# A change to a kernel

A Trainium2 kernel in raw Bass for eight cores. Each change is traced through the code before it is run; then its result is given, and at the end why.

## The inputs

From the reference program:

~~~python
D_MODEL = 1024
BATCH = 8
SEQ = 4096
DEPTH = 4
N_MIXERS = 3
N_META = 16
NORM_EPS = 1e-6
FOX_HEADS = 16
FOX_HEAD_DIM = D_MODEL // FOX_HEADS
FOX_Q_BLOCK = 128
FOX_IN = 4 * D_MODEL + FOX_HEADS
GLA_HEADS = 4
GLA_DK = D_MODEL // 2 // GLA_HEADS
GLA_DV = D_MODEL // GLA_HEADS
GLA_GATE_RANK = 16
GLA_GATE_NORMALIZER = 16.0
GLA_CHUNK = 64
GLA_QK = GLA_HEADS * GLA_DK
GLA_V = GLA_HEADS * GLA_DV
GLA_IN = 2 * GLA_QK + 2 * GLA_V + GLA_GATE_RANK
GDN_HEADS = 8
GDN_DK = 128
GDN_DV = 128
GDN_CONV = 4
GDN_CHUNK = 64
GDN_CONV_DIM = 2 * GDN_HEADS * GDN_DK + GDN_HEADS * GDN_DV
GDN_IN = GDN_CONV_DIM + GDN_HEADS * GDN_DV + 2 * GDN_HEADS
D_FF = ((-(-8 * D_MODEL // 3) + 255) // 256) * 256
N_FOX = (DEPTH + 2) // 3
N_GLA = (DEPTH + 1) // 3
N_GDN = DEPTH // 3
def setup_inputs(seed: int = 0) -> dict:
    key = jax.random.key(seed)
    ks = jax.random.split(key, 24)
    def nrm(k, shape, fan_in):
        return jax.random.normal(k, shape, jnp.float32) * (fan_in ** -0.5)
    def gain(k, shape):
        return 1.0 + 0.02 * jax.random.normal(k, shape, jnp.float32)
    dt = jnp.exp(jax.random.uniform(ks[20], (N_GDN, GDN_HEADS), jnp.float32, np.log(1e-3), np.log(1e-1)))
    return {
        "x": jax.random.normal(ks[0], (BATCH, SEQ, D_MODEL), jnp.float32),
        "meta_tokens": jax.random.normal(ks[1], (N_META, D_MODEL), jnp.float32),
        "norm_mix": gain(ks[2], (DEPTH, D_MODEL)),
        "norm_ffn": gain(ks[3], (DEPTH, D_MODEL)),
        "w_gate_up": nrm(ks[4], (DEPTH, D_MODEL, 2 * D_FF), D_MODEL),
        "w_down": nrm(ks[5], (DEPTH, D_FF, D_MODEL), D_FF),
        "fox_w_in": nrm(ks[6], (N_FOX, D_MODEL, FOX_IN), D_MODEL),
        "fox_b_f": 2.0 + 0.5 * jax.random.normal(ks[7], (N_FOX, FOX_HEADS), jnp.float32),
        "fox_q_gain": gain(ks[8], (N_FOX, FOX_HEAD_DIM)),
        "fox_k_gain": gain(ks[9], (N_FOX, FOX_HEAD_DIM)),
        "fox_w_out": nrm(ks[10], (N_FOX, D_MODEL, D_MODEL), D_MODEL),
        "gla_w_in": nrm(ks[11], (N_GLA, D_MODEL, GLA_IN), D_MODEL),
        "gla_w_alpha2": nrm(ks[12], (N_GLA, GLA_GATE_RANK, GLA_QK), GLA_GATE_RANK),
        "gla_b_alpha": 0.1 * jax.random.normal(ks[13], (N_GLA, GLA_QK), jnp.float32),
        "gla_o_gain": gain(ks[14], (N_GLA, GLA_DV)),
        "gla_w_out": nrm(ks[15], (N_GLA, GLA_V, D_MODEL), GLA_V),
        "gdn_w_in": nrm(ks[16], (N_GDN, D_MODEL, GDN_IN), D_MODEL),
        "gdn_conv_w": nrm(ks[17], (N_GDN, GDN_CONV, 1, GDN_CONV_DIM), GDN_CONV),
        "gdn_a_log": jnp.log(jax.random.uniform(ks[18], (N_GDN, GDN_HEADS), jnp.float32, 1.0, 16.0)),
        "gdn_dt_bias": dt + jnp.log(-jnp.expm1(-dt)),
        "gdn_o_gain": gain(ks[19], (N_GDN, GDN_DV)),
        "gdn_w_out": nrm(ks[21], (N_GDN, GDN_HEADS * GDN_DV, D_MODEL), GDN_HEADS * GDN_DV),
    }
~~~

## The kernel

This version passes the check below. Parts that the changes do not touch are left out, as marked.

~~~python
import contextlib
import numpy as np
import concourse.bass as bass
import concourse.mybir as mybir
from concourse.bass_utils import run_bass_kernel_spmd
F32 = mybir.dt.float32
BF16 = mybir.dt.bfloat16
AF = mybir.ActivationFunctionType
ALU = mybir.AluOpType
AX = mybir.AxisListType
ASETS = {AF.Exp: "lnexp", AF.Ln: "lnexp", AF.Silu: "silu", AF.Sigmoid: "sigmoid", AF.Sqrt: "sqrt"}
T = 4224
NT = 33
D = 1024
DFF = 2816
NFC = 22
EPS = 1e-6
GROUPS = [(g * 4, 4) for g in range(8)] + [(32, 1)]
ENGS = ("tensor", "vector", "scalar", "gpsimd", "sync")
ARENA_WORDS = 53000
SLOTA_WORDS = 8 * 2 * 2816 // 2
WINDOW = {"tensor": 192, "vector": 48, "scalar": 48, "gpsimd": 32, "sync": 40}
class Buf:
    __slots__ = ("name", "lastw", "readers", "sem", "excl")
    def __init__(self, name, sem, lastw):
# ... lines 26 to 28 left out
        self.sem = sem
        self.excl = False
class Op:
    __slots__ = ("eng", "fn", "deps", "odeps", "signal", "semkey", "val", "isdma", "cost", "aset")
    def __init__(self, eng, fn, deps, odeps, semkey, isdma, cost, aset):
        self.eng = eng
# ... lines 35 to 41 left out
        self.cost = cost
# ... lines 43 to 62 left out
class Prog:
# ... lines 64 to 69 left out
    def newsem(self, kind):
        if self.free_sems[kind]:
            return self.free_sems[kind].pop()
        self.nsem += 1
        return "%s%03d" % (kind, self.nsem)
    def buf(self, name, dma=False):
        kind = "w" if dma == "sw" else "d"
        return Buf(name, self.newsem(kind) if dma else None, self.cur_barrier)
    def add(self, eng, fn, reads=(), writes=(), dsem=None, cost=100.0, aset=None):
        reads = _bufs(reads)
        writes = _bufs(writes)
# ... lines 81 to 91 left out
        isdma = dsem is not None
        semkey = dsem if isdma else eng
# ... lines 94 to 97 left out
        self.ops.append(Op(eng, fn, deps, odeps, semkey, isdma, cost, aset))
# ... lines 99 to 240 left out
class MK:
# ... lines 242 to 245 left out
        self.dbg = dbg
        self.stop = stop
        self.nc = bass.Bass("TRN2", target_bir_lowering=False)
        self.P = Prog(self.nc)
        self.live = []
        self.extra_live = []
        self.slotA_live = False
        self.off = 0
    def din(self, name, shape, dt=F32):
        return self.nc.dram_tensor(name, list(shape), dt, kind="ExternalInput").ap()
    def dscr(self, name, shape, dt):
        return self.nc.dram_tensor(name, list(shape), dt, kind="Internal").ap()
    def mark(self):
        return (self.off, len(self.live))
    def release(self, m):
        for b in self.live[m[1]:]:
            if b.sem is not None:
                self.P.free_sems[b.sem[0]].append(b.sem)
        del self.live[m[1]:]
        self.off = m[0]
    def tile(self, p, shape, dt, name="t", dma=False):
        n = int(np.prod(shape))
        words = n if dt == F32 else (n + 1) // 2
        off = self.off
        self.off += words
        lim = ARENA_WORDS - (SLOTA_WORDS if self.slotA_live else 0)
        assert self.off <= lim, ("SBUF arena overflow", name, self.off, lim)
        ap = self.SB[0:p, off:off + words]
        if dt != F32:
            ap = ap.bitcast(dt)[:, 0:n]
        if len(shape) == 2:
            ap = ap.rearrange("p (a b) -> p a b", a=shape[0])
        elif len(shape) == 3:
            ap = ap.rearrange("p (a b c) -> p a b c", a=shape[0], b=shape[1])
        b = self.P.buf(name, dma)
        self.live.append(b)
        return Tl(ap, b)
    def slot_tile(self, shape, name):
# ... lines 284 to 286 left out
        off = ARENA_WORDS - SLOTA_WORDS
# ... lines 288 to 292 left out
    def slot_free(self, tl):
        self.extra_live.remove(tl.b)
        self.P.free_sems["w"].append(tl.b.sem)
        self.slotA_live = False
    def barrier(self):
        P = self.P
        d = self.dummy
        idx = P.add("gpsimd", lambda e: e.memset(d.ap[:, 0:1], 0.0), [], list(self.live) + list(self.extra_live), cost=1000.0)
        P.cur_barrier = idx
    def mm(self, out, lhsT, rhs, start, stop, reads, writes):
        n = _fs(rhs)
        c = max(n / 2.0, 60.0) * (2.0 if rhs.dtype == F32 else 1.0) + 4.0
        self.P.add("tensor", lambda e: e.matmul(out, lhsT=lhsT, rhs=rhs, start=start, stop=stop), reads, writes, cost=c)
    def tr(self, out, in_, ident, reads, writes):
        self.P.add("tensor", lambda e: e.transpose(out=out, in_=in_, identity=ident), reads, writes, cost=90.0)
    def act(self, out, in_, func, reads, writes, scale=1.0, bias=None, accum=None):
        kw = {}
        if bias is not None:
            kw["bias"] = bias
        if accum is not None:
            kw["accum_out"] = accum
        c = _fs(in_) / 1.2 + (370.0 if accum is not None else 180.0)
        self.P.add("scalar", lambda e: e.activation(out=out, in_=in_, func=func, scale=scale, **kw), reads, writes, cost=c,
                   aset=ASETS.get(func))
    def _vc(self, eng, ap):
        return _fs(ap) / 0.96 + 150.0 if eng == "vector" else _fs(ap) / 0.45 + 150.0
    def tt(self, out, in0, in1, op, reads, writes, eng="vector"):
        self.P.add(eng, lambda e: e.tensor_tensor(out=out, in0=in0, in1=in1, op=op), reads, writes, cost=self._vc(eng, out))
    def ts(self, out, in0, s1, op0, reads, writes, s2=None, op1=None, eng="vector", accum=None):
        kw = {}
        if op1 is not None:
            kw["op1"] = op1
        if accum is not None:
            kw["accum_out"] = accum
        self.P.add(eng, lambda e: e.tensor_scalar(out=out, in0=in0, scalar1=s1, scalar2=s2, op0=op0, **kw), reads, writes,
                   cost=self._vc(eng, out))
    def stt(self, out, in0, scalar, in1, op0, op1, reads, writes, eng="vector"):
        self.P.add(eng, lambda e: e.scalar_tensor_tensor(out=out, in0=in0, scalar=scalar, in1=in1, op0=op0, op1=op1), reads, writes,
                   cost=self._vc(eng, out))
    def cp(self, out, in_, reads, writes, eng="vector"):
        self.P.add(eng, lambda e: e.tensor_copy(out=out, in_=in_), reads, writes, cost=self._vc(eng, out))
    def recip(self, out, in_, reads, writes):
        self.P.add("vector", lambda e: e.reciprocal(out=out, in_=in_), reads, writes, cost=self._vc("vector", out))
    def memset(self, ap, val, writes, eng="gpsimd"):
        self.P.add(eng, lambda e: e.memset(ap, val), [], writes, cost=self._vc(eng, ap))
    def ld(self, tl, dst, src, eng="sync", extra_reads=(), **kw):
        c = 2000.0 + _nb(dst) / 0.12
        self.P.add(eng, lambda e: e.dma_start(out=dst, in_=src, **kw), list(extra_reads), [tl], dsem=tl.b.sem, cost=c)
    def st(self, dst, tl, src, eng="sync", **kw):
        c = 2000.0 + _nb(src) / 0.12
        self.P.add(eng, lambda e: e.dma_start(out=dst, in_=src, **kw), [tl], [], dsem=tl.b.sem, cost=c)
    def stD(self, dst, tl, src, dbuf, eng="sync"):
        c = 2000.0 + _nb(src) / 0.12
        self.P.add(eng, lambda e: e.dma_start(out=dst, in_=src), [tl], [dbuf], dsem=tl.b.sem, cost=c)
    def ldw(self, tl, dst, src):
        c = 3000.0 + _nb(src) / 0.12
        self.P.add("gpsimd", lambda e: e.dma_start(out=dst, in_=src, max_dma_last_dim=4096), [], [tl], dsem=tl.b.sem, cost=c)
    def bank(self, i, n=1):
        return self.PS[:, 512 * i:512 * (i + n)]
    def bankb(self, i):
        return self.PS[:, 512 * i:512 * (i + 1)].bitcast(BF16)
    def build(self):
        nc = self.nc
        m = self
        m.h0 = m.din("h0", [T, D])
        m.consts = m.din("consts", [6, 128, 128])
        m.norm_mix = m.din("norm_mix_t", [4, 128, 8])
        m.norm_ffn = m.din("norm_ffn_t", [4, 128, 8])
# ... lines 361 to 367 left out
        m.gla_w_in = m.din("gla_w_in", [1, D, 3088])
        m.gla_w_alpha2 = m.din("gla_w_alpha2", [1, 16, 512])
        m.gla_ba = m.din("gla_ba", [1, 128, 4])
        m.gla_og = m.din("gla_og", [1, 64, D])
        m.gla_w_out = m.din("gla_w_out", [1, D, D])
        m.gdn_w_in = m.din("gdn_w_in", [1, D, 4112])
        m.gdn_cw = m.din("gdn_cw", [1, 128, 24, 4])
        m.gdn_alog = m.din("gdn_alog", [1, 16, 1])
        m.gdn_dtb = m.din("gdn_dtb", [1, 16, 1])
        m.gdn_og = m.din("gdn_og", [1, 128, D])
        m.gdn_w_out = m.din("gdn_w_out", [1, D, D])
# ... lines 379 to 396 stand in the diff
        m.QE = m.dscr("QE", [8, 128, T], BF16)
        m.TOKD = m.dscr("TOKD", [NT, 128, 32], F32)
        m.KE = m.dscr("KE", [8, 128, T], BF16)
        m.BD = m.dscr("BD", [8, T], F32)
        m.EBD = m.dscr("EBD", [8, T], F32)
        m.ebd = m.P.buf("ebd")
        with contextlib.ExitStack() as st:
            m.SB = st.enter_context(nc.sbuf_tensor("arena", [128, ARENA_WORDS], F32))
            m.PS = st.enter_context(nc.psum_tensor("psum", [128, 4096], F32))
            m.pb = [m.P.buf("bank%d" % i) for i in range(8)]
            for b_ in m.pb:
                b_.excl = True
            m.live.extend(m.pb)
            m.dummy = m.tile(128, [2], F32, "dummy")
            cf = m.tile(128, [6, 128], F32, "cf", dma=True)
            m.ld(cf, cf.ap, m.consts.rearrange("c p f -> p c f"))
            cb = m.tile(128, [6, 128], BF16, "cb")
            m.cp(cb.ap, cf.ap, [cf], [cb])
            m.cf, m.cb = cf, cb
            m.identb = cb.ap[:, 0, :]
            m.Ub = cb.ap[:, 1, :]
            m.BDb = cb.ap[:, 5, :]
# ... lines 419 to 424 left out
            for l in layers:
                kind, j = l % 3, l // 3
# ... lines 427 to 441 left out
                last = (l == layers[-1])
# ... lines 443 to 445 left out
            m.barrier()
# ... lines 447 to 454 left out
        m.act(junk.ap, hT.ap, AF.Square, [hT], [junk, ss], accum=ss.ap[:, 0:1])
        m.act(ss.ap[:, 1:2], ss.ap[:, 0:1], AF.Sqrt, [ss], [ss], scale=1.0 / D, bias=EPS)
        m.recip(ss.ap[:, 2:3], ss.ap[:, 1:2], [ss], [ss])
        m.act(y.ap, hT.ap, AF.Copy, [hT, ss], [y], scale=ss.ap[:, 2:3])
# ... lines 459 to 477 left out
    def prologue(self, l0=0):
        m = self
        mk = m.mark()
        w = m.norm_work(4)
        hs = [m.tile(128, [D], F32, "h", dma=True) for _ in range(3)]
        for i in range(NT + 1):
            if i < NT:
                t = i
                hT = hs[t % 3]
                m.ld(hT, hT.ap, m.h0[t * 128:(t + 1) * 128, :])
                m.st(m.H[t * 128:(t + 1) * 128, :], hT, hT.ap)
                m.norm_a(t, hT, w)
            if i - 1 >= 0:
                m.norm_b(i - 1, m.gmix.ap[:, l0, :], w)
        m.barrier()
        m.release(mk)
    def store_out(self, t, hT):
        m = self
        if t == 0:
            m.st(m.out[0:112, :], hT, hT.ap[16:128, :])
        elif t == NT - 1:
            m.st(m.out[(NT - 1) * 128 - 16:(NT - 1) * 128, :], hT, hT.ap[0:16, :])
        else:
            m.st(m.out[t * 128 - 16:t * 128 + 112, :], hT, hT.ap)
    def c1(self, w_out, gain, gate, l):
        m = self
        mk = m.mark()
        W = m.tile(128, [8, D], BF16, "wout", dma="sw")
        for kc in range(8):
            m.ldw(W, W.ap[:, kc, :], w_out[kc * 128:(kc + 1) * 128, :])
        m.Wgu = m.slot_tile([8, 2 * DFF], "wgu")
        for kc in range(8):
# ... lines 510 to 527 stand in the diff
                m.tr(pT[:, c, :], om.ap[:, c * 128:(c + 1) * 128], m.identb, [om, m.cb], [m.pb[pbk]])
            oT = omT[t % 3]
# ... lines 530 to 540 stand in the diff
            m.norm_a(t, hT, w)
        for i in range(NT + 2):
            if i < NT:
                s1(i)
            if 0 <= i - 1 < NT:
                s2(i - 1)
            if 0 <= i - 2 < NT:
                m.norm_b(i - 2, gain, w)
        m.barrier()
        m.release(mk)
    def c2a(self, l):
        m = self
        W = m.Wgu
        m.mkd = m.mark()
        m.Wd = m.tile(128, [NFC, D], BF16, "wd", dma="sw")
        for fc in range(NFC):
            m.ldw(m.Wd, m.Wd.ap[:, fc, :], m.w_down[l, fc * 128:(fc + 1) * 128, :])
        mk = m.mark()
        ytgs = [m.tile(128, [4, 8, 128], BF16, "ytg", dma=True) for _ in range(2)]
# ... lines 560 to 562 left out
        for gi, (t0, nt) in enumerate(GROUPS):
            GW = nt * 128
            ytg = ytgs[gi % 2]
# ... lines 566 to 581 left out
        m.barrier()
        m.release(mk)
        m.slot_free(m.Wgu)
    def c2b(self, l, gain, last):
        m = self
        mk = m.mkd
        W = m.Wd
# ... lines 589 to 591 left out
        tiles = []
        for gi, (t0, nt) in enumerate(GROUPS):
            for ti in range(nt):
                tiles.append((gi, t0, nt, ti))
        def s2(k):
            gi, t0, nt, ti = tiles[k]
            GW = nt * 128
            ag = ags[gi % 2]
            if ti == 0:
                m.ld(ag, ag.ap[:, :, 0:GW], m.ACTT[:, :, t0 * 128:t0 * 128 + GW].rearrange("f p t -> p f t"))
            t = t0 + ti
            hT = hs[k % 3]
            m.ld(hT, hT.ap, m.H[t * 128:(t + 1) * 128, :])
            b0 = 2 * (k % 2)
            for nh in range(2):
                for fc in range(NFC):
                    m.mm(m.bank(b0 + nh), lhsT=ag.ap[:, fc, ti * 128:(ti + 1) * 128], rhs=W.ap[:, fc, nh * 512:(nh + 1) * 512],
                         start=(fc == 0), stop=(fc == NFC - 1), reads=[ag, W], writes=[m.pb[b0 + nh]])
            m.tt(hT.ap, hT.ap, m.bank(b0, 2), ALU.add, [hT, m.pb[b0], m.pb[b0 + 1]], [hT])
            if last:
                m.store_out(t, hT)
                if m.dbg:
                    m.st(m.H[t * 128:(t + 1) * 128, :], hT, hT.ap)
            else:
                m.st(m.H[t * 128:(t + 1) * 128, :], hT, hT.ap)
                m.norm_a(t, hT, w)
        for i in range(NT + 1):
            if i < NT:
                s2(i)
            if not last and 0 <= i - 1 < NT:
                m.norm_b(i - 1, gain, w)
        m.barrier()
        m.release(mk)
# ... lines 625 to 638 stand in the diff
            hT = hs[t % 3]
            if src is not None:
                m.ld(hT, hT.ap, src[t * 128:(t + 1) * 128, :])
            else:
                bt = m.tile(128, [D], BF16, "bt", dma=True) if t == 0 else bt
                m.ld(bt, bt.ap, getattr(m, m.dbg)[t])
                m.cp(hT.ap, bt.ap, [bt], [hT])
            m.st(m.dbg_out[t * 128:(t + 1) * 128, :], hT, hT.ap)
        m.barrier()
        m.release(mk)
    def fox(self, j):
# ... lines 650 to 655 stand in the diff
            m.ldw(W, W.ap[:, kc, :], m.fox_w_in[j, kc * 128:(kc + 1) * 128, :])
        gq = m.tile(128, [2], F32, "gq", dma=True)
        gk = m.tile(128, [1], F32, "gk", dma=True)
        nbf = m.tile(16, [1], F32, "nbf", dma=True)
        m.ld(gq, gq.ap[:, 0:1], m.fox_qg[j])
        m.ld(gk, gk.ap, m.fox_kg[j])
        m.ld(nbf, nbf.ap, m.fox_bf[j])
        m.ts(nbf.ap, nbf.ap, -1.0, ALU.mult, [nbf], [nbf])
        m.ts(gq.ap[:, 1:2], gq.ap[:, 0:1], 0.125, ALU.mult, [gq], [gq])
# ... lines 665 to 673 stand in the diff
        for gi, (t0, nt) in enumerate(GROUPS):
            GW = nt * 128
# ... lines 676 to 820 stand in the diff
        m = self
        mk0 = m.mark()
        ELAST = m.tile(128, [4, 2 * NT], F32, "elast")
        mk = m.mark()
        W = m.tile(128, [8, 3088], BF16, "win", dma="sw")
        for kc in range(8):
            m.ldw(W, W.ap[:, kc, :], m.gla_w_in[j, kc * 128:(kc + 1) * 128, :])
        Wa = m.tile(16, [512], BF16, "wa", dma="sw")
        m.ldw(Wa, Wa.ap, m.gla_w_alpha2[j])
        nba = m.tile(128, [4], F32, "nba", dma=True)
        m.ld(nba, nba.ap, m.gla_ba[j])
        m.ts(nba.ap, nba.ap, -1.0, ALU.mult, [nba], [nba])
# ... lines 833 to 835 left out
        ytgs = [m.tile(128, [4, 8, 128], BF16, "ytg", dma=True) for _ in range(2)]
# ... lines 837 to 843 left out
        vos = [m.tile(128, [D], BF16, "vo", dma=True) for _ in range(2)]
        gos = [m.tile(128, [D], BF16, "go", dma=True) for _ in range(2)]
        k = 0
        kh = 0
        kt = 0
        for gi, (t0, nt) in enumerate(GROUPS):
            GW = nt * 128
            tok0 = t0 * 128
            nch = 2 * nt
            ch0 = 2 * t0
            ytg = ytgs[gi % 2]
            m.ld(ytg, ytg.ap[:, 0:nt].rearrange("p t c k -> p t (c k)"), m.YT[t0:t0 + nt].rearrange("t p f -> p t f"))
            def fjob(col0, M):
                nonlocal k
                bk = k % 2
                k += 1
                o = m.bank(bk)[0:M, 0:GW].rearrange("p (t k) -> p t k", t=nt)
                for kc in range(8):
                    m.mm(o, lhsT=W.ap[:, kc, col0:col0 + M], rhs=ytg.ap[:, 0:nt, kc, :],
                         start=(kc == 0), stop=(kc == 7), reads=[W, ytg], writes=[m.pb[bk]])
                return bk
            bk = fjob(3072, 16)
# ... lines 866 to 900 left out
            for ti in range(nt):
                t = t0 + ti
                for which in range(2):
                    col0 = 1024 + which * 1024
                    b0 = 4 + 2 * which
# ... lines 906 to 909 left out
                    if which == 0:
                        vo = vos[kt % 2]
                        m.cp(vo.ap, m.bank(b0, 2), [m.pb[b0], m.pb[b0 + 1]], [vo])
                        m.st(m.VS[t], vo, vo.ap)
                    else:
                        go = gos[kt % 2]
# ... lines 916 to 918 left out
        m.barrier()
        m.release(mk)
        mk = m.mark()
        og = m.tile(64, [D], F32, "og", dma=True)
# ... lines 923 to 933 left out
        ons = [m.tile(64, [D], F32, "on") for _ in range(2)]
        oms = [m.tile(64, [D], BF16, "om", dma=True) for _ in range(2)]
# ... lines 936 to 939 left out
        def loads(gi):
            t0, nt = GROUPS[gi]
            g = gs_[gi % 2]
            GW = nt * 128
            tok0 = t0 * 128
            nch = 2 * nt
            m.ld(g["qg"], g["qg"].ap[:, :, 0:GW], m.QG[0:4, :, tok0:tok0 + GW].rearrange("h d t -> d h t"))
            m.ld(g["kg"], g["kg"].ap[:, :, 0:GW], m.KG[0:4, :, tok0:tok0 + GW].rearrange("h d t -> d h t"))
            m.ld(g["kdt"], g["kdt"].ap[:, 0:nch, :], KTf[tok0:tok0 + GW, 0:512].rearrange("(c s) f -> s c f", s=64))
            m.ld(g["vs"], g["vs"].ap[:, 0:nch, :], VSf[tok0:tok0 + GW, :].rearrange("(c s) f -> s c f", s=64))
            m.ld(g["rs"], g["rs"].ap[:, 0:nch, :], GSf[tok0:tok0 + GW, :].rearrange("(c s) f -> s c f", s=64))
# ... lines 951 to 953 left out
        for gi, (t0, nt) in enumerate(GROUPS):
# ... lines 955 to 958 left out
            tok0 = t0 * 128
            for cc in range(2 * nt):
                cs_ = slice(cc * 64, (cc + 1) * 64)
                ab = (c % 2) * 256
# ... lines 963 to 974 left out
                ob = 3 + 2 * (c % 2)
# ... lines 976 to 984 left out
                om = oms[c % 2]
# ... lines 986 to 996 left out
        m.barrier()
        m.release(mk)
        m.release(mk0)
    def gdn(self, j):
        m = self
        mk0 = m.mark()
        ELB = m.tile(128, [2 * NT, 8], F32, "ELB")
        identf = m.cf.ap[:, 0, :]
# ... lines 1005 to 1007 left out
    def gdn_proj(self, j, ELB, identf):
        m = self
        mk = m.mark()
        W = m.tile(128, [8, 4112], BF16, "win", dma="sw")
        for kc in range(8):
# ... lines 1013 to 1015 left out
        og = m.tile(128, [D], F32, "og", dma=True)
# ... lines 1017 to 1036 left out
        ytgs = [m.tile(128, [4, 8, 128], BF16, "ytg", dma=True) for _ in range(2)]
        xps = [m.tile(128, [516], BF16, "xp") for _ in range(3)]
        sils = [m.tile(128, [512], F32, "sil") for _ in range(16)]
        sqs = [m.tile(128, [512], BF16, "sq") for _ in range(2)]
        rss = [m.tile(128, [512], F32, "rs") for _ in range(2)]
        outb = [m.tile(128, [512], BF16, "ob", dma=True) for _ in range(6)]
        ktts = [m.tile(128, [4, 128], BF16, "ktt", dma=True) for _ in range(3)]
        gos = [m.tile(128, [512], F32, "go") for _ in range(2)]
# ... lines 1045 to 1061 left out
        kt = 0
        for gi, (t0, nt) in enumerate(GROUPS):
# ... lines 1064 to 1069 left out
            def fjob(col0, M):
                nonlocal k
                bk = k % 2
                k += 1
                o = m.bank(bk)[0:M, 0:GW].rearrange("p (t k) -> p t k", t=nt)
                for kc in range(8):
                    m.mm(o, lhsT=W.ap[:, kc, col0:col0 + M], rhs=ytg.ap[:, 0:nt, kc, :],
                         start=(kc == 0), stop=(kc == 7), reads=[W, ytg], writes=[m.pb[bk]])
                return bk
# ... lines 1079 to 1187 left out
        m.barrier()
        m.release(mk)
    def gdn_scan(self, j, ELB, identf):
# ... lines 1191 to 1197 left out
        mk = m.mark()
# ... lines 1199 to 1203 left out
        HP = (slice(0, 64), slice(64, 128))
# ... lines 1205 to 1215 left out
        for hh in range(2):
# ... lines 1217 to 1222 left out
        ons = [m.tile(128, [512], F32, "on") for _ in range(2)]
        oms = [m.tile(128, [512], BF16, "om", dma=True) for _ in range(3)]
# ... lines 1225 to 1369 left out
        for gi in range(min(3, len(G2))):
# ... lines 1371 to 1399 left out
        m.barrier()
# ... lines 1401 to 1404 left out
    I = (p == f)
# ... lines 1406 to 1469 left out
~~~

## The check

Each version is built for the chip and then run in the instruction-level simulator with its race detector on. The run must end, and the outputs must be finite and agree with the reference within bounds. A version can fail by a data race, a semaphore race, a deadlock, NaN or inf, wrong values, a read of memory that it has not written, or a refusal by the build. The simulator fills memory that was never written with NaN and refuses most reads of bytes that still belong to an earlier tile.

## Change 1, to the kernel above

~~~diff
--- before.py
+++ after.py
@@ -379,18 +379,24 @@
         m.gi2 = m.din("gi2", [128, 64])
         m.gnegm = m.din("gnegm", [2, 128, 64])
         m.out = nc.dram_tensor("out", [(NT - 1) * 128, D], F32, kind="ExternalOutput").ap()
-        if m.dbg in ("QA", "KA"):
-            m.dbg_out = nc.dram_tensor("dbg", [16, 68, T], BF16, kind="ExternalOutput").ap()
-        elif m.dbg:
+        if m.dbg:
             m.dbg_out = nc.dram_tensor("dbg", [T, D], F32, kind="ExternalOutput").ap()
         m.H = m.dscr("H", [T, D], F32)
         m.YT = m.dscr("YT", [NT, 128, 1024], BF16)
         m.OM = m.dscr("OM", [NT, 128, 1024], BF16)
         m.GS = m.dscr("GS", [NT, 128, 1024], BF16)
         m.VS = m.dscr("VS", [NT, 128, 1024], BF16)
-        m.QA = m.dscr("QA", [16, 68, T], BF16)
-        m.KA = m.dscr("KA", [16, 68, T], BF16)
         m.ACTT = m.dscr("ACTT", [NFC, 128, T], BF16)
+        m.V32 = m.dscr("V32", [NT, 128, 1024], F32)
+        m.GT = m.dscr("GT", [8, 128, T], BF16)
+        m.OU = m.dscr("OU", [8, 128, T], F32)
+        m.OMT = m.dscr("OMT", [8, 128, T], BF16)
+        m.LS = m.dscr("LS", [16, T], F32)
+        m.RL = m.dscr("RL", [16, T], F32)
+        m.RQ = m.dscr("RQ", [16, T], F32)
+        m.CREF = m.dscr("CREF", [16, len(GROUPS)], F32)
+        m.CQ = m.dscr("CQ", [16, 4, T], BF16)
+        m.CK = m.dscr("CK", [16, 4, T], BF16)
         m.QG = m.dscr("QG", [8, 128, T], BF16)
         m.KG = m.dscr("KG", [8, 128, T], BF16)
         m.KT = m.dscr("KT", [NT, 128, 1024], BF16)
@@ -510,18 +516,22 @@
             m.ldw(m.Wgu, m.Wgu.ap[:, kc, :], m.w_gate_up[l, kc * 128:(kc + 1) * 128, :])
         w = m.norm_work(4)
         hs = [m.tile(128, [D], F32, "h", dma=True) for _ in range(4)]
-        oms = [m.tile(128, [D], BF16, "om", dma=True) for _ in range(3)]
-        gss = [m.tile(128, [D], BF16, "gs", dma=True) for _ in range(3)] if gate else None
-        omT = [m.tile(128, [8, 128], BF16, "omT") for _ in range(3)]
+        if gate:
+            omg = [m.tile(128, [8, 512], BF16, "omg", dma=True) for _ in range(2)]
+        else:
+            oms = [m.tile(128, [D], BF16, "om", dma=True) for _ in range(3)]
+            omT = [m.tile(128, [8, 128], BF16, "omT") for _ in range(3)]
         def s1(t):
             hT = hs[t % 4]
+            m.ld(hT, hT.ap, m.H[t * 128:(t + 1) * 128, :])
+            if gate:
+                if t % 4 == 0:
+                    n = min(512, T - t * 128)
+                    og = omg[(t // 4) % 2]
+                    m.ld(og, og.ap[:, :, 0:n], m.OMT[:, :, t * 128:t * 128 + n].rearrange("c p t -> p c t"))
+                return
             om = oms[t % 3]
-            m.ld(hT, hT.ap, m.H[t * 128:(t + 1) * 128, :])
             m.ld(om, om.ap, m.OM[t])
-            if gate:
-                gs = gss[t % 3]
-                m.ld(gs, gs.ap, m.GS[t])
-                m.tt(om.ap, om.ap, gs.ap, ALU.mult, [om, gs], [om], eng="gpsimd")
             pbk = 6 + t % 2
             pT = m.bankb(pbk).rearrange("p (c k) -> p c k", c=8)
             for c in range(8):
@@ -530,11 +540,16 @@
             m.act(oT.ap, pT, AF.Copy, [m.pb[pbk]], [oT])
         def s2(t):
             hT = hs[t % 4]
-            oT = omT[t % 3]
+            if gate:
+                oT = omg[(t // 4) % 2]
+                oap = oT.ap[:, :, (t % 4) * 128:(t % 4 + 1) * 128]
+            else:
+                oT = omT[t % 3]
+                oap = oT.ap
             b0 = 2 * (t % 2)
             for nh in range(2):
                 for kc in range(8):
-                    m.mm(m.bank(b0 + nh), lhsT=oT.ap[:, kc, :], rhs=W.ap[:, kc, nh * 512:(nh + 1) * 512],
+                    m.mm(m.bank(b0 + nh), lhsT=oap[:, kc, :], rhs=W.ap[:, kc, nh * 512:(nh + 1) * 512],
                          start=(kc == 0), stop=(kc == 7), reads=[oT, W], writes=[m.pb[b0 + nh]])
             m.tt(hT.ap, hT.ap, m.bank(b0, 2), ALU.add, [hT, m.pb[b0], m.pb[b0 + 1]], [hT])
             m.st(m.H[t * 128:(t + 1) * 128, :], hT, hT.ap)
@@ -625,14 +640,6 @@
     def dump_dbg(self):
         m = self
         mk = m.mark()
-        if m.dbg in ("QA", "KA"):
-            tt_ = [m.tile(68, [T], BF16, "dq", dma=True) for _ in range(2)]
-            for h in range(16):
-                m.ld(tt_[h % 2], tt_[h % 2].ap, getattr(m, m.dbg)[h])
-                m.st(m.dbg_out[h], tt_[h % 2], tt_[h % 2].ap)
-            m.barrier()
-            m.release(mk)
-            return
         src = {"H": m.H}.get(m.dbg, None)
         hs = [m.tile(128, [D], F32, "h", dma=True) for _ in range(3)]
         for t in range(NT):
@@ -650,6 +657,13 @@
         m = self
         mk0 = m.mark()
         lf = m.tile(16, [T], F32, "lf")
+        m.fox_proj(j, lf)
+        Wd = m.tile(128, [sum(t0 for t0, _ in GROUPS), 16], F32, "Wd")
+        m.fox_decay(lf, Wd)
+        m.fox_attn(Wd)
+        m.release(mk0)
+    def fox_proj(self, j, lf):
+        m = self
         mk = m.mark()
         W = m.tile(128, [8, 4112], BF16, "win", dma="sw")
         for kc in range(8):
@@ -665,9 +679,9 @@
         ytgs = [m.tile(128, [4, 8, 128], BF16, "ytg", dma=True) for _ in range(2)]
         sqs = [m.tile(128, [512], BF16, "sq") for _ in range(3)]
         sds = [m.tile(128, [512], F32, "sd") for _ in range(3)]
-        qhs = [m.tile(128, [512], BF16, "qh", dma=True) for _ in range(3)]
-        vos = [m.tile(128, [D], BF16, "vo", dma=True) for _ in range(2)]
-        gos = [m.tile(128, [D], BF16, "go", dma=True) for _ in range(2)]
+        qhs = [m.tile(128, [512], BF16, "qh", dma=True) for _ in range(4)]
+        gos = [m.tile(128, [512], BF16, "go", dma=True) for _ in range(4)]
+        vos = [m.tile(128, [D], F32, "vo", dma=True) for _ in range(3)]
         et = m.tile(16, [512], F32, "et")
         k = 0
         kt = 0
@@ -676,145 +690,265 @@
             tok0 = t0 * 128
             ytg = ytgs[gi % 2]
             m.ld(ytg, ytg.ap[:, 0:nt].rearrange("p t c k -> p t (c k)"), m.YT[t0:t0 + nt].rearrange("t p f -> p t f"))
-            for c in range(17):
+            def fjob(col0, M):
+                nonlocal k
                 bk = k % 4
-                M = 128 if c < 16 else 16
-                cw0 = c * 128 if c < 16 else 4096
+                k += 1
                 o = m.bank(bk)[0:M, 0:GW].rearrange("p (t k) -> p t k", t=nt)
                 for kc in range(8):
-                    m.mm(o, lhsT=W.ap[:, kc, cw0:cw0 + M], rhs=ytg.ap[:, 0:nt, kc, :],
+                    m.mm(o, lhsT=W.ap[:, kc, col0:col0 + M], rhs=ytg.ap[:, 0:nt, kc, :],
                          start=(kc == 0), stop=(kc == 7), reads=[W, ytg], writes=[m.pb[bk]])
-                if c == 16:
-                    m.act(et.ap[:, 0:GW], m.bank(bk)[0:16, 0:GW], AF.Exp, [m.pb[bk], nbf], [et], scale=-1.0, bias=nbf.ap[:, 0:1])
-                    m.act(lf.ap[:, tok0:tok0 + GW], et.ap[:, 0:GW], AF.Ln, [et], [lf], bias=1.0)
-                else:
-                    sq = sqs[k % 3]
-                    sd = sds[k % 3]
-                    qh = qhs[k % 3]
-                    bs = 4 + k % 2
-                    m.act(sq.ap[:, 0:GW], m.bank(bk)[:, 0:GW], AF.Square, [m.pb[bk]], [sq])
-                    m.mm(m.bank(bs)[:, 0:GW], lhsT=m.BDb, rhs=sq.ap[:, 0:GW], start=True, stop=True, reads=[sq, m.cb], writes=[m.pb[bs]])
-                    m.act(sd.ap[:, 0:GW], m.bank(bs)[:, 0:GW], AF.Sqrt, [m.pb[bs]], [sd], scale=1.0 / 64, bias=EPS)
-                    m.recip(sd.ap[:, 0:GW], sd.ap[:, 0:GW], [sd], [sd])
-                    g = gq.ap[:, 1:2] if c < 8 else gk.ap[:, 0:1]
-                    m.stt(qh.ap[:, 0:GW], m.bank(bk)[:, 0:GW], g, sd.ap[:, 0:GW], ALU.mult, ALU.mult, [m.pb[bk], sd, gq, gk], [qh])
-                    dst = m.QA if c < 8 else m.KA
-                    hd = 2 * (c % 8)
-                    m.st(dst[hd, 0:64, tok0:tok0 + GW], qh, qh.ap[0:64, 0:GW])
-                    m.st(dst[hd + 1, 0:64, tok0:tok0 + GW], qh, qh.ap[64:128, 0:GW])
-                k += 1
+                return bk
+            bk = fjob(4096, 16)
+            m.act(et.ap[:, 0:GW], m.bank(bk)[0:16, 0:GW], AF.Exp, [m.pb[bk], nbf], [et], scale=-1.0, bias=nbf.ap[:, 0:1])
+            m.act(lf.ap[:, tok0:tok0 + GW], et.ap[:, 0:GW], AF.Ln, [et], [lf], bias=1.0)
+            for c in range(16):
+                bk = fjob(c * 128, 128)
+                sq = sqs[c % 3]
+                sd = sds[c % 3]
+                qh = qhs[c % 4]
+                bs = 4 + c % 2
+                m.act(sq.ap[:, 0:GW], m.bank(bk)[:, 0:GW], AF.Square, [m.pb[bk]], [sq])
+                m.mm(m.bank(bs)[:, 0:GW], lhsT=m.BDb, rhs=sq.ap[:, 0:GW], start=True, stop=True, reads=[sq, m.cb], writes=[m.pb[bs]])
+                m.act(sd.ap[:, 0:GW], m.bank(bs)[:, 0:GW], AF.Ln, [m.pb[bs]], [sd], scale=1.0 / 64, bias=EPS)
+                m.act(sd.ap[:, 0:GW], sd.ap[:, 0:GW], AF.Exp, [sd], [sd], scale=-0.5)
+                g = gq.ap[:, 1:2] if c < 8 else gk.ap[:, 0:1]
+                m.stt(qh.ap[:, 0:GW], m.bank(bk)[:, 0:GW], g, sd.ap[:, 0:GW], ALU.mult, ALU.mult, [m.pb[bk], sd, gq, gk], [qh])
+                dst = m.QG if c < 8 else m.KG
+                m.st(dst[c % 8, :, tok0:tok0 + GW], qh, qh.ap[:, 0:GW])
             for ti in range(nt):
                 t = t0 + ti
-                for which in range(2):
-                    col0 = 2048 + which * 1024
-                    b0 = 6
-                    for nh in range(2):
-                        for kc in range(8):
-                            m.mm(m.bank(b0 + nh), lhsT=ytg.ap[:, ti, kc, :], rhs=W.ap[:, kc, col0 + nh * 512:col0 + (nh + 1) * 512],
-                                 start=(kc == 0), stop=(kc == 7), reads=[ytg, W], writes=[m.pb[b0 + nh]])
-                    if which == 0:
-                        vo = vos[kt % 2]
-                        m.cp(vo.ap, m.bank(b0, 2), [m.pb[b0], m.pb[b0 + 1]], [vo])
-                        m.st(m.VS[t], vo, vo.ap)
-                    else:
-                        go = gos[kt % 2]
-                        m.act(go.ap, m.bank(b0, 2), AF.Sigmoid, [m.pb[b0], m.pb[b0 + 1]], [go])
-                        m.st(m.GS[t], go, go.ap)
+                vo = vos[kt % 3]
                 kt += 1
+                for nh in range(2):
+                    b0 = 6 + nh
+                    for kc in range(8):
+                        m.mm(m.bank(b0), lhsT=ytg.ap[:, ti, kc, :], rhs=W.ap[:, kc, 2048 + nh * 512:2048 + (nh + 1) * 512],
+                             start=(kc == 0), stop=(kc == 7), reads=[ytg, W], writes=[m.pb[b0]])
+                    m.cp(vo.ap[:, nh * 512:(nh + 1) * 512], m.bank(b0), [m.pb[b0]], [vo])
+                m.st(m.V32[t], vo, vo.ap)
+            for c in range(8):
+                bk = fjob(3072 + c * 128, 128)
+                go = gos[c % 4]
+                m.act(go.ap[:, 0:GW], m.bank(bk)[:, 0:GW], AF.Sigmoid, [m.pb[bk]], [go])
+                m.st(m.GT[c, :, tok0:tok0 + GW], go, go.ap[:, 0:GW])
         m.barrier()
         m.release(mk)
+    def fox_decay(self, lf, Wd):
+        m = self
         mk = m.mark()
+        NG = len(GROUPS)
         ones = m.tile(16, [T], F32, "ones")
-        C = m.tile(16, [T], F32, "C")
+        C = m.tile(16, [T], F32, "C", dma=True)
+        Cr = m.tile(16, [T], F32, "Cr")
+        RQ = m.tile(16, [T], F32, "RQ", dma=True)
+        cr = m.tile(16, [NG], F32, "cr", dma=True)
+        crb = m.tile(128, [16, NG], F32, "crb", dma=True)
+        Ct = m.tile(128, [NT, 16], F32, "Ct")
+        identf = m.cf.ap[:, 0, :]
         m.memset(ones.ap, 1.0, [ones])
         m.P.add("vector", lambda e: e.tensor_tensor_scan(out=C.ap, data0=ones.ap, data1=lf.ap, initial=0.0,
-                                                         op0=ALU.mult, op1=ALU.subtract), [ones, lf], [C])
+                                                         op0=ALU.mult, op1=ALU.subtract), [ones, lf], [C], cost=9000.0)
+        crd = m.P.buf("crd")
+        for gi, (t0, nt) in enumerate(GROUPS):
+            m.cp(cr.ap[:, gi:gi + 1], C.ap[:, t0 * 128:t0 * 128 + 1], [C], [cr])
+        m.stD(m.CREF[:, :], cr, cr.ap, crd)
+        m.ld(crb, crb.ap, m.CREF[:, :].unsqueeze(0).to_broadcast([128, 16, NG]), extra_reads=[crd])
+        for gi, (t0, nt) in enumerate(GROUPS):
+            sl = slice(t0 * 128, (t0 + nt) * 128)
+            m.ts(Cr.ap[:, sl], C.ap[:, sl], cr.ap[:, gi:gi + 1], ALU.subtract, [C, cr], [Cr])
+        m.act(RQ.ap, Cr.ap, AF.Exp, [Cr], [RQ])
+        m.st(m.RQ[:, :], RQ, RQ.ap)
+        pt = m.PS[:, 0:NT * 16]
+        for t in range(NT):
+            b = (t * 16) // 512
+            m.tr(pt[:, t * 16:(t + 1) * 16], C.ap[:, t * 128:(t + 1) * 128], identf[0:16, 0:16], [C, m.cf], [m.pb[b]])
+        m.cp(Ct.ap.rearrange("p t h -> p (t h)"), pt, [m.pb[0], m.pb[1]], [Ct])
+        o = 0
+        for gi, (t0, nt) in enumerate(GROUPS):
+            if t0 == 0:
+                continue
+            m.tt(Wd.ap[:, o:o + t0, :], crb.ap[:, :, gi].unsqueeze(1).to_broadcast([128, t0, 16]), Ct.ap[:, 0:t0, :], ALU.subtract,
+                 [crb, Ct], [Wd])
+            o += t0
+        m.act(Wd.ap.rearrange("p t h -> p (t h)"), Wd.ap.rearrange("p t h -> p (t h)"), AF.Exp, [Wd], [Wd])
         chi = m.tile(16, [T], BF16, "chi", dma=True)
         clo = m.tile(16, [T], BF16, "clo", dma=True)
         nchi = m.tile(16, [T], BF16, "nchi", dma=True)
         nclo = m.tile(16, [T], BF16, "nclo", dma=True)
         oneb = m.tile(16, [T], BF16, "oneb", dma=True)
         m.memset(oneb.ap, 1.0, [oneb])
-        m.cp(chi.ap, C.ap, [C], [chi])
-        m.tt(clo.ap, C.ap, chi.ap, ALU.subtract, [C, chi], [clo])
+        m.cp(chi.ap, Cr.ap, [Cr], [chi])
+        m.tt(clo.ap, Cr.ap, chi.ap, ALU.subtract, [Cr, chi], [clo])
         m.ts(nchi.ap, chi.ap, -1.0, ALU.mult, [chi], [nchi])
         m.ts(nclo.ap, clo.ap, -1.0, ALU.mult, [clo], [nclo])
         for row, (qsrc, ksrc) in enumerate(((chi, oneb), (clo, oneb), (oneb, nchi), (oneb, nclo))):
-            m.st(m.QA[:, 64 + row, :], qsrc, qsrc.ap)
-            m.st(m.KA[:, 64 + row, :], ksrc, ksrc.ap)
+            m.st(m.CQ[:, row, :], qsrc, qsrc.ap)
+            m.st(m.CK[:, row, :], ksrc, ksrc.ap)
         m.barrier()
         m.release(mk)
-        m.release(mk0)
+    def fox_attn(self, Wd):
+        m = self
         mk = m.mark()
-        OMS = m.tile(128, [NT, D], BF16, "oms", dma=True)
-        qa = [m.tile(68, [T], BF16, "qa", dma=True) for _ in range(2)]
-        ka = [m.tile(68, [T], BF16, "ka", dma=True) for _ in range(2)]
-        v1 = [m.tile(128, [NT, 65], BF16, "v1", dma=True) for _ in range(2)]
-        pts = [m.tile(128, [512], BF16, "pt") for _ in range(3)]
-        rec = m.tile(128, [4], F32, "rec")
+        NG = len(GROUPS)
+        assert GROUPS[-1][1] == 1
+        HP = (slice(0, 64), slice(64, 128))
+        HR = (slice(0, 4), slice(64, 68))
+        qt = [m.tile(128, [T], BF16, "qt", dma=True) for _ in range(2)]
+        kt = [m.tile(128, [T], BF16, "kt", dma=True) for _ in range(2)]
+        cq = [m.tile(128, [T], BF16, "cq", dma=True) for _ in range(2)]
+        ck = [m.tile(128, [T], BF16, "ck", dma=True) for _ in range(2)]
+        v1 = [m.tile(128, [NT, 2, 65], F32, "v1", dma=True) for _ in range(2)]
+        vd = m.tile(128, [NT, 2, 65], BF16, "vd")
+        vps = [m.tile(128, [NT - 1, 2, 65], BF16, "vp") for _ in range(2)]
+        pts = [m.tile(128, [2, 512], BF16, "pt") for _ in range(4)]
+        rqs = [m.tile(65, [2, 512], F32, "rq", dma=True) for _ in range(3)]
+        osb = [m.tile(65, [2, 512], F32, "osb", dma=True) for _ in range(2)]
+        os8 = m.tile(65, [2, 128], F32, "os8", dma=True)
+        rl = m.tile(66, [128], F32, "rl", dma=True)
+        NQ = 528 if T % 528 == 0 else 128
+        ous = [m.tile(128, [NQ], F32, "ou", dma=True) for _ in range(2)]
+        rls = [m.tile(128, [NQ], F32, "rls", dma=True) for _ in range(2)]
+        gts = [m.tile(128, [NQ], BF16, "gt", dma=True) for _ in range(2)]
+        ots = [m.tile(128, [NQ], BF16, "ot", dma=True) for _ in range(2)]
         for s in range(2):
-            m.memset(v1[s].ap[:, :, 64:65], 1.0, [v1[s]])
-        def loads(h):
-            s = h % 2
-            m.ld(qa[s], qa[s].ap, m.QA[h])
-            m.ld(ka[s], ka[s].ap, m.KA[h])
-            for a in range(3):
-                m.ld(v1[s], v1[s].ap[:, a * 11:(a + 1) * 11, 0:64],
-                     m.VS[a * 11:(a + 1) * 11, :, h * 64:(h + 1) * 64].rearrange("t p d -> p t d"))
+            m.memset(v1[s].ap[:, :, :, 64:65], 1.0, [v1[s]])
+            m.memset(cq[s].ap, 0.0, [cq[s]])
+            m.memset(ck[s].ap, 0.0, [ck[s]])
+        m.memset(os8.ap, 0.0, [os8])
+        m.memset(os8.ap[64:65, :, 16:128], 1.0, [os8], eng="vector")
+        woff = {}
+        o = 0
+        for gi, (t0, nt) in enumerate(GROUPS):
+            woff[gi] = o
+            o += t0
+        def loads(p):
+            s = p % 2
+            m.ld(qt[s], qt[s].ap, m.QG[p])
+            m.ld(kt[s], kt[s].ap, m.KG[p])
+            for hh in range(2):
+                m.ld(cq[s], cq[s].ap[HR[hh], :], m.CQ[2 * p + hh])
+                m.ld(ck[s], ck[s].ap[HR[hh], :], m.CK[2 * p + hh])
+                m.ld(v1[s], v1[s].ap[:, :, hh, 0:64],
+                     m.V32[:, :, (2 * p + hh) * 64:(2 * p + hh + 1) * 64].rearrange("t p d -> p t d"))
         loads(0)
-        osb = [m.tile(65, [512], F32, "osb") for _ in range(2)]
-        identf = m.cf.ap[:, 0, :]
-        LA = 2
-        cnt = 0
-        gcnt = 0
-        for h in range(16):
-            s = h % 2
-            if h + 1 < 16:
-                loads(h + 1)
-            items = []
+        st_ = {"u": 0, "a": 0, "rq": 0, "n": 0, "ob": 0}
+        pend = []
+        def flush(n):
+            while len(pend) > n:
+                pend.pop(0)()
+        def s_unit(p, q0, tiles, masked):
+            s = p % 2
+            u = st_["u"]
+            st_["u"] += 1
+            b = 2 * (u % 2)
+            P = pts[u % 4]
+            w0 = min(off for (_, off, _, _) in tiles)
+            w1 = max(off + n for (_, off, _, n) in tiles)
+            for (J, off, qo, n) in tiles:
+                for hh in range(2):
+                    m.mm(m.bank(b + hh)[:, off:off + n], lhsT=kt[s].ap[HP[hh], J * 128:(J + 1) * 128],
+                         rhs=qt[s].ap[HP[hh], q0 + qo:q0 + qo + n], start=True, stop=not masked, reads=[kt[s], qt[s]], writes=[m.pb[b + hh]])
+                if masked:
+                    for hh in range(2):
+                        m.mm(m.bank(b + hh)[:, off:off + n], lhsT=ck[s].ap[HP[hh], J * 128:(J + 1) * 128],
+                             rhs=cq[s].ap[HP[hh], q0 + qo:q0 + qo + n], start=False, stop=True, reads=[ck[s], cq[s]], writes=[m.pb[b + hh]])
+            m.act(P.ap[:, :, w0:w1], m.bank(b, 2).rearrange("p (h q) -> p h q", h=2)[:, :, w0:w1], AF.Exp, [m.pb[b], m.pb[b + 1]], [P])
+            if masked:
+                mw = min(128, w1 - w0)
+                m.tt(P.ap[:, :, w0:w0 + mw], P.ap[:, :, w0:w0 + mw], m.Ub[:, 0:mw].unsqueeze(1).to_broadcast([128, 2, mw]), ALU.mult,
+                     [P, m.cb], [P], eng="gpsimd")
+            return P
+        def pv(ab, V, items, P, first, last):
+            for i, (J, off, qo, n) in enumerate(items):
+                for hh in range(2):
+                    m.mm(m.bank(ab + hh)[0:65, qo:qo + n], lhsT=V.ap[:, J, hh, :], rhs=P.ap[:, hh, off:off + n],
+                         start=(first and i == 0), stop=(last and i == len(items) - 1), reads=[V, P], writes=[m.pb[ab + hh]])
+        def norm(p, q0, n, oud, rld):
+            k = st_["n"] % 2
+            st_["n"] += 1
+            ou, rr, gt, ot = ous[k], rls[k], gts[k], ots[k]
+            m.ld(ou, ou.ap[:, 0:n], m.OU[p, :, q0:q0 + n], extra_reads=[oud])
+            for hh in range(2):
+                m.ld(rr, rr.ap[HP[hh], 0:n], m.RL[2 * p + hh, q0:q0 + n].unsqueeze(0).to_broadcast([64, n]), extra_reads=[rld])
+            m.ld(gt, gt.ap[:, 0:n], m.GT[p, :, q0:q0 + n])
+            m.tt(ou.ap[:, 0:n], ou.ap[:, 0:n], rr.ap[:, 0:n], ALU.mult, [ou, rr], [ou])
+            m.tt(ot.ap[:, 0:n], ou.ap[:, 0:n], gt.ap[:, 0:n], ALU.mult, [ou, gt], [ot], eng="gpsimd")
+            m.st(m.OMT[p, :, q0:q0 + n], ot, ot.ap[:, 0:n])
+        later = []
+        for p in range(8):
+            s = p % 2
+            if p + 1 < 8:
+                loads(p + 1)
+            oud, ld_, rld = m.P.buf("oud"), m.P.buf("ld"), m.P.buf("rld")
+            vcast = [False]
+            def do_vcast():
+                if not vcast[0]:
+                    vcast[0] = True
+                    m.cp(vd.ap, v1[s].ap, [v1[s]], [vd], eng="gpsimd")
             for gi, (t0, nt) in enumerate(GROUPS):
-                for J in range(t0 + nt):
-                    items.append((gi, t0, nt, J))
-            def emit_s(k):
-                gi, t0, nt, J = items[k]
-                Wq = nt * 128
                 q0 = t0 * 128
-                c0 = max(0, J - t0) * 128
-                sb = 4 + (cnt + k) % 3
-                p = pts[(cnt + k) % 3]
-                m.mm(m.bank(sb)[:, c0:Wq], lhsT=ka[s].ap[:, J * 128:(J + 1) * 128], rhs=qa[s].ap[:, q0 + c0:q0 + Wq],
-                     start=True, stop=True, reads=[ka[s], qa[s]], writes=[m.pb[sb]])
-                m.act(p.ap[:, c0:Wq], m.bank(sb)[:, c0:Wq], AF.Exp, [m.pb[sb]], [p])
-                if J >= t0:
-                    m.tt(p.ap[:, c0:c0 + 128], p.ap[:, c0:c0 + 128], m.Ub, ALU.mult, [p, m.cb], [p], eng="gpsimd")
-            def emit_pv(k):
-                gi, t0, nt, J = items[k]
-                Wq = nt * 128
-                c0 = max(0, J - t0) * 128
-                p = pts[(cnt + k) % 3]
-                ab = (gcnt + gi) % 2
-                last = (J == t0 + nt - 1)
-                m.mm(m.bank(ab)[0:65, c0:Wq], lhsT=v1[s].ap[:, J, :], rhs=p.ap[:, c0:Wq],
-                     start=(J == 0), stop=last, reads=[p, v1[s]], writes=[m.pb[ab]])
-                if last:
-                    ob = osb[(gcnt + gi) % 2]
-                    m.cp(ob.ap[:, 0:Wq], m.bank(ab)[0:65, 0:Wq], [m.pb[ab]], [ob])
-                    pt2 = m.bank(2)[:, 0:nt * 65].rearrange("p (t f) -> p t f", t=nt)
-                    for i in range(nt):
-                        m.tr(pt2[:, i, :], ob.ap[:, i * 128:(i + 1) * 128], identf[0:65, 0:65], [ob, m.cf], [m.pb[2]])
-                    m.recip(rec.ap[:, 0:nt], pt2[:, :, 64], [m.pb[2]], [rec])
-                    m.tt(OMS.ap[:, t0:t0 + nt, h * 64:(h + 1) * 64], pt2[:, :, 0:64],
-                         rec.ap[:, 0:nt].unsqueeze(2).to_broadcast([128, nt, 64]), ALU.mult, [m.pb[2], rec], [OMS])
-            n = len(items)
-            for k in range(n + LA):
-                if k < n:
-                    emit_s(k)
-                if k - LA >= 0:
-                    emit_pv(k - LA)
-            cnt += n
-            gcnt += len(GROUPS)
-        for a in range(3):
-            m.st(m.OM[a * 11:(a + 1) * 11].rearrange("t p d -> p t d"), OMS, OMS.ap[:, a * 11:(a + 1) * 11, :])
+                small = (gi == NG - 1)
+                Wq = 16 if small else nt * 128
+                ob = os8 if small else osb[st_["ob"] % 2]
+                st_["ob"] += 0 if small else 1
+                if t0 > 0:
+                    vp = vps[gi % 2]
+                    m.tt(vp.ap[:, 0:t0], v1[s].ap[:, 0:t0],
+                         Wd.ap[:, woff[gi]:woff[gi] + t0, 2 * p:2 * p + 2].unsqueeze(3).to_broadcast([128, t0, 2, 65]), ALU.mult,
+                         [v1[s], Wd], [vp])
+                    rq = rqs[st_["rq"] % 3]
+                    st_["rq"] += 1
+                    m.ld(rq, rq.ap[:, :, 0:Wq], m.RQ[2 * p:2 * p + 2, q0:q0 + Wq].unsqueeze(0).to_broadcast([65, 2, Wq]))
+                    ab = 4 + 2 * (st_["a"] % 2)
+                    st_["a"] += 1
+                    if small:
+                        units = [[(J, (J % 32) * 16, 0, 16) for J in range(a, min(a + 32, t0))] for a in range(0, t0, 32)]
+                    else:
+                        units = [[(J, 0, 0, Wq)] for J in range(t0)]
+                    for ui, tiles in enumerate(units):
+                        P = s_unit(p, q0, tiles, False)
+                        def job(ab=ab, vp=vp, tiles=tiles, P=P, first=(ui == 0), last=(ui == len(units) - 1), ob=ob, rq=rq, Wq=Wq):
+                            pv(ab, vp, tiles, P, first, last)
+                            if last:
+                                m.tt(ob.ap[:, :, 0:Wq], m.bank(ab, 2)[0:65].rearrange("p (h q) -> p h q", h=2)[:, :, 0:Wq], rq.ap[:, :, 0:Wq],
+                                     ALU.mult, [m.pb[ab], m.pb[ab + 1], rq], [ob])
+                        pend.append(job)
+                        flush(1)
+                do_vcast()
+                ab = 4 + 2 * (st_["a"] % 2)
+                st_["a"] += 1
+                for i in range(nt):
+                    J = t0 + i
+                    tiles = [(J, i * 128, i * 128, Wq - i * 128)]
+                    P = s_unit(p, q0, tiles, True)
+                    def job(ab=ab, tiles=tiles, P=P, first=(i == 0), last=(i == nt - 1), ob=ob, Wq=Wq, t0=t0, p=p, q0=q0, small=small,
+                            oud=oud, ld_=ld_):
+                        pv(ab, vd, tiles, P, first, last)
+                        if last:
+                            src = m.bank(ab, 2)[0:65].rearrange("p (h q) -> p h q", h=2)[:, :, 0:Wq]
+                            if t0 > 0:
+                                m.tt(ob.ap[:, :, 0:Wq], src, ob.ap[:, :, 0:Wq], ALU.add, [m.pb[ab], m.pb[ab + 1], ob], [ob])
+                            else:
+                                m.cp(ob.ap[:, :, 0:Wq], src, [m.pb[ab], m.pb[ab + 1]], [ob])
+                            n = 128 if small else Wq
+                            for hh in range(2):
+                                m.stD(m.OU[p, HP[hh], q0:q0 + n], ob, ob.ap[0:64, hh, 0:n], oud)
+                            m.stD(m.LS[2 * p:2 * p + 2, q0:q0 + n], ob, ob.ap[64:65, :, 0:n], ld_)
+                    pend.append(job)
+                    flush(1)
+                if later:
+                    later.pop(0)()
+            flush(0)
+            def fin(p=p, ld_=ld_, rld=rld):
+                m.ld(rl, rl.ap[0:2 * NT, :], m.LS[2 * p:2 * p + 2, :].rearrange("h (t k) -> (h t) k", k=128), extra_reads=[ld_])
+                m.recip(rl.ap[0:2 * NT, :], rl.ap[0:2 * NT, :], [rl], [rl])
+                m.stD(m.RL[2 * p:2 * p + 2, :].rearrange("h (t k) -> (h t) k", k=128), rl, rl.ap[0:2 * NT, :], rld)
+            later.append(fin)
+            for q in range(0, T, NQ):
+                later.append(lambda p=p, q=q, oud=oud, rld=rld: norm(p, q, min(NQ, T - q), oud, rld))
+        while later:
+            later.pop(0)()
         m.barrier()
         m.release(mk)
     def gla(self, j):
~~~

### Trace

1. Hunks in order.
- Scratch: `QA`/`KA` go. `V32`, `GT`, `OU`, `OMT`, `LS`, `RL`, `RQ`, `CREF`, `CQ`, `CK` come.
- `c1`: the gated path reads `OMT` through `omg` (2 slots) and drops transposes and gate multiply.
- `dump_dbg`: the QA/KA branch goes.
- `fox`: split into `fox_proj`, `fox_decay`, `fox_attn`; `lf` and `Wd` live across them.
- `fox_proj`: `fjob` on banks 0-3, norm sums on 4-5, values on 6-7; rsqrt by Ln and Exp.
- `fox_decay`: per-group reference, `Cr`, `RQ`, `Ct`, `Wd`, hi/lo rows.
- `fox_attn`: head pairs, scores in banks 0-3, sums in 4-7, deferred `job`s and `later`.

2. `c1` ring. t=0 loads `omg[0]`, t=4 loads `omg[1]`, t=8 loads `omg[0]` after `s2(3)` was emitted at i=4. At i=8, `s2(7)` reads `omg[1]`, columns 384:512. At t=32, n = min(512, 4224-4096) = 128 and `s2(32)` reads columns 0:128. `oap[:, kc, :]` is [128,128]. The call passing `gate` is left out.

3. Space in `fox_attn`, in words: qt, kt, cq, ck 8x2112 = 16896; v1 2x4290 = 8580; vd 2145; vps 2x2080 = 4160; pts 2048; rqs 3072; osb 2048; os8 256; rl 128; ous and rls 2112; gts and ots 1056. Sum 42501. `lf` 4224 and `Wd` 144x16 = 2304 make 49029; printed constants add 1154, giving 50183 of 53000. The margin is 2817 words (about 11 KiB) less small gain tiles in left-out lines. The weight slot is freed by `slot_free` earlier. `fox_decay` and `fox_proj` are smaller.

4. Decay algebra. `lf` is ln(1+exp(-f)), so the scan gives C falling. `Cr` = C minus C at group start, at most 0. `Wd` = exp(Cref - C_key), at most 0 in the exponent for earlier keys. The product Wd*RQ is exp(C_q - C_key). No factor exceeds 1; underflow yields 0. The diagonal gets chi+clo against ones, and ones against nchi+nclo: the same difference. Future keys in the 128-block give a positive exponent of some tens, finite before `Ub` zeroes them.

5. `fox_decay` memory. Transpose t writes columns 16t; t=31 ends at 512 in bank 0, t=32 takes 512:528 in bank 1. The copy reads 0:528 under both bank buffers. `CREF` is written with `crd` and read with `extra_reads=[crd]`. The `Wd` offset ends at 0+4+...+28+32 = 144, its size.

6. Scores. `kt[HP[hh]]` starts at partition 0 or 64; hh goes to bank b+hh, so the two row tiles never share a bank. Masked: start=True, stop=False, then the `ck`/`cq` matmul accumulates in the same bank and row tile. Are `cq` rows 4:64 and 68:128 written? `m.memset(cq[s].ap, 0.0, [cq[s]])` fills all; loads replace `HR` rows, ordered by that buffer.

7. The small group, t0=32, Wq=16. One unit holds 32 tiles at offsets 0..496, each with start=True in one bank. The Trainium skill's PSUM page says `first_mm` clears bits, not data, so the 31 earlier slices stay readable. `pv` then accumulates 32 products on columns 0:16. The diagonal tile is (32,0,0,16), mw=16, and `Ub[:, 0:16]` removes pad keys. `os8` columns 16:128 are 0, with 1 in row 64, so the pad reciprocal is 1 and 128 columns go out finite.

8. Diagonal of a full group: i=0 writes columns 0:512 with start; i=1 128:512; i=3 384:512 with stop. All columns get their bits at i=0.

9. Rings against deferral. `flush(1)` leaves one job. Unit u's `pv` is emitted after unit u+1's scores, before P slot u+4. The sum banks alternate 4/6; FIFO keeps the old drain ahead of the new start. `vps[gi%2]` and `rqs` return after their last job. `flush(0)` precedes the next pair's `do_vcast`, so `vd` is safe. `loads(p+1)` overwrites the slot of p-1, whose readers were all emitted.

10. `later`: fin plus 4224/528 = 8 norms = 9 entries; a pair has 9 groups, one pop each. fin reads LS rows as [66,128], matching `rl`. Norms follow fin, with `rld` ordering RL and `oud` ordering OU.

11. Semaphores of `ob`. Three stores share `ob`'s semaphore: OU hh0, OU hh1 (ordered behind hh0 by `oud`), then LS with only `ld_`. Can a wait for hh1 (32 above the base) be met by LS increments? The DMA page warns of exactly this for two DMAs in flight on one semaphore. The next group's OU hh0 waits on hh1 through `oud` while LS may be in flight. Whether `add` orders DMAs of one `semkey` stands in lines 81-91 and 94-97, which are left out. This remains open and is the main doubt.

12. Shapes. The stores of OU are [64,n] on both sides, `rq` is [65,2,Wq] on both. The LS store has destination [2,n] and source `ob.ap[64:65, :, 0:n]` = [1,2,n]: equal counts, different rank. Neither the Trainium skill nor the printed code says if the builder requires equal rank. Each row maps right: element (0,hh,x) to LS row 2p+hh.

13. Operand rules. GpSimd works on `P`, `vd`, `ot`, all SBUF. VectorE ops have one PSUM input. The `vp` multiply has three free dims, [t0,2,65], with a zero step in the last, within the 3-D patterns of `tensor_tensor`. All matmul outputs are at most 512 fp32.

14. `fox_proj`. QG row c%8 carries heads 2(c%8) and 2(c%8)+1, matching `qt` halves. `V32` is fully written per t before the barrier. Ln then Exp at -0.5 equals 1/sqrt. GT holds all 8 chunks per group.

15. Barrier coverage: `oud`, `ld_`, `rld` are not in `live`, but each DMA also reads or writes a live tile, so `OMT` is complete before `c1`.

16. Weighing. Arithmetic, rings, banks and sizes close. Two points depend on unseen lines: the shared semaphore of `ob`, and the rank of the LS store. The riskiest closed access is the packed small-group bank, closed by bits-not-data clearing. The likelier forecast is a pass, with a semaphore race the leading alternative.

Verdict before the run: it passes the check (chance of passing: 64 in 100).

### Result

The version failed with a semaphore race.

~~~text
SemaphoreRace: SP (I-109835) waits for semaphore $105 s_d006 >= 384, which can be met by SP (I-109833) (incremented it to 384) and also by SP (I-109834) (incremented it to 400): on hardware the wait may pass after either.
~~~

## Trying a fix

Step 11 found this race: `s_d006` is likely the semaphore of one `ob`. I-109833 reaches 384 as an OU store, I-109834 reaches 400 as the LS store, ordered only through `ld_`; I-109835 waits on `oud`. One buffer must chain all three stores.

~~~diff
--- before.py
+++ after.py
@@ -881,5 +881,6 @@
             if p + 1 < 8:
                 loads(p + 1)
-            oud, ld_, rld = m.P.buf("oud"), m.P.buf("ld"), m.P.buf("rld")
+            oud, rld = m.P.buf("oud"), m.P.buf("rld")
+            ld_ = oud
             vcast = [False]
             def do_vcast():
~~~

The LS store now writes `oud`, so it follows both OU stores, and the next group's first store, `fin` and `norm` all depend on the LS store, the last of the three. Every increment is then counted by the wait or ordered after it. No tile or semaphore is added. The risk is in left-out `add`, or in a fault hidden so far, such as the rank of the LS store; a pass is likelier. Chance of passing: 77 in 100.

The patched version passed the check.

The pass confirms that ordering the LS store with the OU stores removes the race; which store each instruction is was a guess resting on the left-out `add`, and nothing was run on a chip. The patch cures the fault: all three stores now write `oud`. It gives up any overlap of the LS store with the OU stores and, across groups, of the next group's first OU store with it. That one buffer "must chain" all three was too strict: an LS store that only followed the second OU store would be safe too, because its increment would come after those that each wait on an OU store counts.

## Why change 1 failed

For a wait for at least a count, an uncounted increment is safe when it is ordered after the wait or after the increments counted. By the Trainium skill's DMA page, on trn2 a later DMA's early completions can fill an earlier one's count, so the early pass is real there; harm to data is unclear. Before, `qh` used `st`, with no written buffer to wait on.

The trace in hindsight. Step 11 reached the place and cited the DMA rule, but left it "open" on the thought that `add` might order DMAs of one `semkey`. Step 16 then forecast a pass.

The printed stores already showed the pattern: one semaphore, a buffer `oud` that makes a later DMA wait for one OU store, and an LS store with only `ld_`. A rewrite of `qh` needed both of its stores; with `stD`, a dependency can ask for one store alone.

Step 11 also named only a wait for the second half. If the LS store is issued early, the second half's wait for the first is exposed too.

Step 12's doubt about the rank of the LS store is settled: the patched version keeps that store's shapes and passed. The space sum in step 3 and the nine `later` entries in step 10 recount correctly.

To carry over. When several DMAs share one semaphore and a later instruction can wait for only some of them, check that every other increment of that semaphore is counted by that wait, or ordered after it or after the increments it counts. If one is none of these and the wait can be met by it in place of one that it counts, the wait is a race; an order that only left-out lines could give is not shown.
